# A change to a kernel

A Trainium2 kernel in raw Bass. Each change is traced through the code before it is run; then its result is given, and at the end why.

## The inputs

From the reference program:

~~~python
D_MODEL = 2048
BATCH = 1
SEQ = 256
DEPTH = 1
PLE_DIM = 256
MIX_WIDTH = D_MODEL
HG_KEY = 128
HG_VAL = 128
HG_WIDTH = MIX_WIDTH // 2
HG_HEADS = HG_WIDTH // HG_KEY
ATT_HEAD_DIM = 128
ATT_WIDTH = MIX_WIDTH - HG_WIDTH
ATT_HEADS = ATT_WIDTH // ATT_HEAD_DIM
DILATED_BRANCHES = ((128, 1), (512, 4), (2048, 16))
ATT_BLOCK = 128
CHUNK = 64
D_FF = 5632
CONV_WIDTH = 3
EPS = 1e-6
IN_SIZES = (HG_WIDTH, HG_WIDTH, HG_WIDTH, HG_WIDTH, ATT_WIDTH, ATT_WIDTH, ATT_WIDTH)
IN_COLS = sum(IN_SIZES)
Q_BLOCK = 128
MIX_WIDTH_2 = D_MODEL
DIFF_HEADS = 4
DIFF_QK_DIM = 128
DIFF_V_DIM = 2 * DIFF_QK_DIM
DIFF_WIDTH = DIFF_HEADS * DIFF_V_DIM
GMLP_CHUNK = 128
GMLP_GROUPS = 8
GMLP_GROUP_DIM = 128
GMLP_WIDTH = GMLP_GROUPS * GMLP_GROUP_DIM
IN_DIM = 3 * DIFF_HEADS * 2 * DIFF_QK_DIM // 2 * 2 // 2 * 1 + 0
IN_DIM = 2 * (DIFF_HEADS * 2 * DIFF_QK_DIM) + DIFF_WIDTH + 2 * GMLP_WIDTH
NUM_BUCKETS = 32
MAX_DISTANCE = 128
FFN_HIDDEN = ((8 * D_MODEL // 3 + 255) // 256) * 256
def setup_inputs(seed=0):
    out = dict(first_inputs(seed))
    for name, value in second_inputs(seed + 1).items():
        if name != "x":
            out[name + "_2"] = value
    return out
def setup_inputs(seed=0):
    import zlib
    import numpy as np
    out = dict(_drawn_inputs(seed))
    spreads = {}
    factors = {'conv_b': 2.922,
     'ffn_norm_g_2': 2.906,
     'lambda_q1_2': 5.532,
     'lambda_k2_2': 64.0,
     'subln_g_2': 3.622,
     'gmlp_ln_g_2': 5.632,
     'gmlp_ln_b_2': 23.254,
     'gmlp_b_2': 4.703}
    for name, (base, spread) in spreads.items():
        noise = np.random.default_rng([zlib.crc32(name.encode()), seed]).standard_normal(out[name].shape)
        drawn = base * np.exp(spread * noise) if base else spread * noise
        out[name] = __import__('jax').numpy.asarray(drawn.astype(out[name].dtype))
    for name, factor in factors.items():
        out[name] = (out[name] * factor).astype(out[name].dtype)
    return out
~~~

## The kernel

This version passes the check below. Parts that the changes do not touch are left out, as marked.

~~~python
import itertools
from contextlib import ExitStack
import concourse.bass as bass
import numpy as np
from concourse import mybir
ALU = mybir.AluOpType
ACT = mybir.ActivationFunctionType
AX = mybir.AxisListType
F32 = mybir.dt.float32
F32R = mybir.dt.float32r
U32 = mybir.dt.uint32
P = 128
# ... lines 13 to 17 left out
CH = 2048
# ... lines 19 to 31 left out
HALVES = {"out1": 10, "down1": 36, "down1b": 38, "pg1": 40, "out2": 54, "down2": 80, "down2b": 82, "pg2": 84}
# ... lines 33 to 35 left out
H_AFTER = {"out1": "up", "down1": "pg1", "pg1": "in2", "out2": "glu", "down2": "pg2", "pg2": "out"}
# ... lines 37 to 41 left out
SEVEN = {"down2": (3, 5, 7, 9, 11, 13, 15, 17), "down2b": (3, 5, 7, 9, 11, 13, 15, 17)}
SEVEN_BEFORE = {"down2": 0, "down2b": 8}
# ... lines 44 to 48 left out
PHASES = [("in1", 7, 8, 4), ("out1", 2, 8, 4), ("pe1", 1, 2, 1), ("up", 11, 8, 4), ("down1", 1, 22, 11),
          ("down1b", 1, 22, 11), ("pe2", 1, 2, 1), ("pg1", 2, 8, 4), ("in2", 5, 8, 4), ("out2", 2, 8, 4),
          ("glu", 11, 8, 4), ("down2", 1, 22, 11), ("down2b", 1, 22, 11), ("pg2", 2, 8, 4)]
OUT_PIECES = [(0, 0, 1024), (0, 1024, 1024), (1, 0, 512), (1, 512, 512), (1, 1024, 512)]
FIRST_HALVES = 5
RAW = 4
# ... lines 55 to 69 left out
def in_turn(ph, i):
    return ph == "out2" or ph in ("pg1", "in2", "glu", "pg2") and isinstance(i, int) and i == 0
def stream_plan():
    plan, chunk, group, used = {}, 0, 0, [0] * RAW
    last = [None] * RAW
    for name, iters, body, per in PHASES:
        uses = [len(range(s, body, RAW)) for s in range(RAW)]
        back = [[RAW] * body for _ in range(2)]
        for i in range(iters):
            for j in range(body):
                c = chunk + i * body + j
                if last[j % RAW] is not None:
                    back[min(i, 1)][j] = min(back[min(i, 1)][j], c - last[j % RAW])
                last[j % RAW] = c
        plan[name] = dict(iters=iters, body=body, per=per, chunk=chunk, group=group,
                          used=list(used), uses=uses, back=back)
        chunk += iters * body
        group += 2 * IN1_ROWS if name == "in1" else 0
        used = [u + iters * n for u, n in zip(used, uses)]
    return plan
def two_blocks_program(nc: bass.Bass, t: dict, out: bass.AP):
    plan = stream_plan()
    ctx = ExitStack()
    with ctx:
# ... lines 94 to 96 left out
        def sem(name):
            if name not in sems:
                sems[name] = ctx.enter_context(nc.semaphore(name))
            return sems[name]
        raw = [sb(f"raw{i}", [P, CH]) for i in range(RAW)]
# ... lines 102 to 205 left out
        sums = [xw(4096 + 1536 * n, 1536) for n in range(2)]
        sums_low = [xa_r[:, 4096 + 1536 * n:4096 + 1536 * (n + 1)] for n in range(2)]
        sums_high = {"down2": xa_r[:, 0:1536], "down2b": ff_r[:, 0:1536]}
        form_slots = {"down2": [xw(1536 + 1024 * n, 1024) for n in range(2)], "down2b": [ffw(1536 + 1024 * n, 1024) for n in range(2)]}
        form_factors = {"down2": [xa_r[:, 1536 + 1024 * n:1536 + 1024 * (n + 1)] for n in range(2)],
                        "down2b": [ff_r[:, 1536 + 1024 * n:1536 + 1024 * (n + 1)] for n in range(2)]}
        first_product = {"down2": xw(3584, 512), "down2b": ffw(3584, 512)}
        product_sums = {ph: [form_slots[ph][0][:, 0:512], form_slots[ph][0][:, 512:1024]] for ph in SEVEN}
# ... lines 214 to 221 left out
        def staged_half(blocks, a):
            return blocks.rearrange("p (i a k r) -> p a k i r", i=4, a=2, r=32)[:, a]
        def staged_tile(blocks, k):
            return blocks.rearrange("p (i a k r) -> p k a i r", i=4, a=2, r=32)[:, k]
# ... lines 226 to 264 left out
        def chunk_no(ph, i, j):
            return plan[ph]["chunk"] + i * plan[ph]["body"] + j
        def seven_no(ph, c):
            return SEVEN_BEFORE[ph] + SEVEN[ph].index(c)
        def landed_count(ph, j):
            return (plan[ph]["used"][j % RAW] + j // RAW + 1) * 16
        def iterations(eng, ph, body, peel=0, unroll=False, tail=0):
            n = plan[ph]["iters"]
# ... lines 273 to 282 left out
        def steps(by_iteration):
            return lambda i: by_iteration[i]() if isinstance(i, int) and i in by_iteration else None
# ... lines 285 to 289 left out
        def _(sp):
            def weight(w, k0, nk, c0, n):
                return w.rearrange("(k p) n -> p k n", p=P)[:, k0:k0 + nk, bass.ds(c0, n)]
            def load(ph, i, j, src, peeled=True):
                pl = plan[ph]
                s = j % RAW
                c = chunk_no(ph, i, j)
                if not (ph == "in1" and isinstance(i, int) and i == 0 and j < RAW):
                    back = pl["back"][i > 0][j] if isinstance(i, int) else \
# ... lines 299 to 301 left out
                sp.dma_start(raw[s][:, :].rearrange("p (k n) -> p k n", k=k), src).then_inc(sem(f"raw_landed{s}"), 16)
            def columns(ph, mats, width, kts=KT, at=None, order=None, peel=0, column=None, after=None):
                def body(i):
                    for j in range(plan[ph]["body"]):
                        if at and j in at:
                            at[j](i)
                        if ph == "in1" and isinstance(i, int) and i == 0 and j < RAW:
# ... lines 309 to 323 left out
            def first_weights(j, half, landed):
                sp.dma_start(raw[j][:, 1024 * half:1024 * (half + 1)].rearrange("p (k n) -> p k n", k=2),
# ... lines 326 to 378 left out
            def load_down_row(i):
                sp.wait_ge(sem("up_low"), plan["up"]["iters"])
                load_row("down1", t["ln_ffn_post"])
            def load_final_row(i):
                if i == 0:
                    sp.wait_ge(sem("chunks_multiplied"), plan["pg2"]["chunk"])
# ... lines 385 to 395 left out
            def load_second_p(i):
                sp.wait_ge(sem("up_product"), plan["up"]["iters"])
                sp.wait_ge(sem("p_landed"), 96)
                load_p(2, t["p_2"][0, 0].rearrange("(a p) d -> p a d", p=P))
            def put_away(ph):
                no = int(ph[-1])
                sp.wait_ge(sem("pe_read"), 4 * no)
                sp.dma_start(embeds_dram[no - 1], pe_out[ph]).then_inc(sem("pe_stored"), 16)
# ... lines 404 to 407 left out
            def take_back(ph):
                no = int(ph[-1])
                sp.wait_ge(sem("pe_stored"), 16 * no)
                sp.dma_start(pe_back[ph], embeds_dram[no - 1]).then_inc(sem("pe_loaded"), 16)
            def take_first(i):
                sp.wait_ge(sem("chunks_multiplied"), plan["down1"]["chunk"])
                take_back("pe1")
            def take_second():
                sp.wait_ge(sem("h_ready"), H_READY["pg2"] + 4)
                sp.wait_ge(sem("chunks_multiplied"), plan["pg2"]["chunk"])
# ... lines 418 to 432 left out
            def paired(ph, w, c0, at):
                for j in range(plan[ph]["body"]):
# ... lines 435 to 437 left out
                    if j - 2 in SEVEN[ph]:
                        take_forms(ph, j - 2)
            def put_forms(e):
                first = (e - 1) * 1024
                sp.wait_ge(sem("forms_low"), e)
                sp.dma_start(forms_dram[:, first:first + 1024] if isinstance(e, int) else forms_dram[:, bass.ds(first, 1024)],
                             forms[:, :].bitcast(F32)).then_inc(sem("forms_stored"), 16)
            def take_forms(ph, c):
                n, first = SEVEN[ph].index(c), (c // 2 - 1) * 1024
                sp.wait_ge(sem("forms_stored"), 16 * (c // 2))
                sp.wait_ge(sem("chunks_multiplied"), chunk_no(ph, 0, c - 4) + 1 if n >= 2 else plan[ph]["chunk"])
                sp.dma_start(form_factors[ph][n % 2].bitcast(F32), forms_dram[:, first:first + 1024]).then_inc(sem(f"forms_landed{n % 2}"), 16)
            def put_h(i):
                if isinstance(i, int) and i == 0:
# ... lines 452 to 457 left out
            def take_h(i):
                sp.wait_ge(sem("up_summed1"), plan["up"]["iters"])
                for n in range(3):
                    sp.dma_start(h_parts[n], h_dram[n]).then_inc(sem("h_back"), 16)
            def earlier(f):
                return lambda i: None if isinstance(i, int) and i == 0 else f(i)
# ... lines 464 to 480 left out
            def at_step(n, f):
                return lambda i: f() if isinstance(i, int) and i == n else None
# ... lines 483 to 488 left out
            columns("up", [(t["w_up"][0], 0), (t["w_up"][0], FF)], 512, peel=2,
                    at={1: earlier(lambda i: put_up_blocks(i - 1, 0)), 2: earlier(lambda i: take_up_blocks(i - 1, 0)),
                        5: earlier(lambda i: put_up_blocks(i - 1, 1)), 6: put_h},
                    after=lambda i: put_away("pe1") if isinstance(i, int) and i == 0 else None)
            w = t["w_down"][0]
            columns("down1", [(w, 0), (w, 512)], 1024, kts=FT,
                    at={1: lambda i: put_up_blocks(plan["up"]["iters"] - 1, 0), 2: lambda i: take_up_blocks(plan["up"]["iters"] - 1, 0),
                        5: lambda i: put_up_blocks(plan["up"]["iters"] - 1, 1), 6: lambda i: take_up_blocks(plan["up"]["iters"] - 1, 1),
# ... lines 497 to 564 left out
            def glu_fifth(i):
                if isinstance(i, int) and i == 0:
                    take_h_blocks("glu", 2)
                elif not isinstance(i, int) or i >= 3:
                    put_forms(i - 2)
            columns("glu", [(t["ffn_w1_2"][0], 0), (t["ffn_w3_2"][0], 0)], 512, peel=3,
                    at={4: at_step(0, lambda: put_h_blocks("glu", 2)), 5: glu_fifth,
                        6: lambda i: put_h_blocks("glu", 3) if isinstance(i, int) and i == 0 else put_blocks(i),
                        7: lambda i: take_h_blocks("glu", 3) if isinstance(i, int) and i == 0 else take_blocks(i)})
            w = t["ffn_w2_2"][0]
            paired("down2", w, 0,
                   at={6: lambda: put_blocks(plan["glu"]["iters"]), 7: lambda: take_blocks(plan["glu"]["iters"])})
# ... lines 577 to 583 left out
            for no, (a, c0, n) in enumerate(OUT_PIECES):
                sp.wait_ge(sem("out_rows_too"), no + 1)
# ... lines 586 to 607 left out
        def _(pool):
# ... lines 609 to 636 left out
            pool.wait_ge(sem("modulo_ready"), 2)
            then(pool.memset(count, 1.0))
            then(pool.affine_select(out=count[:, 0:P], in_=count[:, 0:P], compare_op=ALU.is_ge, fill=0.0,
                                    base=1 - P, pattern=[[1, P]], channel_multiplier=1))
            for b in range(3):
                then(pool.tensor_tensor(count[:, b * P:(b + 1) * P], count[:, b * P:(b + 1) * P],
                                        modulo if b else mirrored_modulo, ALU.add))
            then(pool.affine_select(out=count[:, P:S], in_=count[:, P:S], compare_op=ALU.is_ge, fill=0.0,
                                    base=0, pattern=[[1, P]], channel_multiplier=-1))
            pool.affine_select(out=count[:, S:S + P], in_=count[:, S:S + P], compare_op=ALU.is_ge, fill=0.0,
                               base=0, pattern=[[-1, P]], channel_multiplier=1).then_inc(sem("masks_ready"), 1)
            def up_products(i):
                pool.wait_ge(sem("up_gate_ready"), i + 1)
                pool.wait_ge(sem("up_conv1"), i * 8 + 8)
                pool.tensor_tensor(ff_sum[1][:, :, :], ff_out[0][:, :, :], ff_out[1][:, :, :], ALU.mult)\
                    .then_inc(sem("up_product"), 1)
                pool.wait_ge(sem("up_high"), i + 1)
                pool.tensor_tensor(g[:, bass.ds(i * 4, 4), S:2 * S], ff_sum[1][:, :, :],
                                   g[:, bass.ds(i * 4, 4), 0:S].bitcast(F32), ALU.subtract).then_inc(sem("up_low"), 1)
            def form_sums(e):
                if not (isinstance(e, int) and e == FORM_TILES[0]):
                    pool.wait_ge(sem("forms_stored"), (e - 1) * 16)
                of = lambda k, a: staged_tile(staged, k)[:, a]
                s1, s2, s3, s4 = [forms_work[:, 512 + P * n:512 + P * (n + 1)].rearrange("p (i r) -> p i r", r=32) for n in range(4)]
                pool.tensor_tensor(s3, of(2, 0), of(2, 1), ALU.subtract)
                pool.tensor_tensor(s1, of(2, 1), of(3, 1), ALU.add).then_inc(sem("forms_summed"), 1)
                pool.wait_ge(sem("forms_summed"), e * 3 - 2)
                pool.tensor_tensor(s2, s1, of(2, 0), ALU.subtract).then_inc(sem("forms_summed"), 1)
                pool.wait_ge(sem("forms_summed"), e * 3 - 1)
                pool.tensor_tensor(s4, of(3, 0), s2, ALU.subtract).then_inc(sem("forms_summed"), 1)
            def form_lows(e):
                pool.wait_ge(sem("forms_high"), e)
                pool.tensor_tensor(forms[:, 512:1024], forms_work[:, 512:1024], forms[:, 0:512].bitcast(F32), ALU.subtract)\
                    .then_inc(sem("forms_low"), 1)
            def glu_lows(i):
                formed = not isinstance(i, int) or i in FORM_TILES
                pool.wait_ge(sem("glu_high"), i + 1)
                if formed:
                    form_sums(i)
                for a in range(2):
                    last = pool.tensor_tensor(in_blocks(g[:, bass.ds(i * 4, 4), S + a * P:S + (a + 1) * P]), staged_half(staged, a),
                                              in_blocks(g[:, bass.ds(i * 4, 4), a * P:(a + 1) * P].bitcast(F32)), ALU.subtract)
# ... lines 679 to 690 stand in the diff
            def high(ph, i, j):
                pl = plan[ph]
                s = j % RAW
                if j >= pl["body"]:
                    s, i, j = j - pl["body"], i + 1, j - pl["body"]
                c = chunk_no(ph, i, j)
                act.wait_ge(sem(f"raw_landed{s}"), (i * pl["uses"][s] + (pl["used"][s] + j // RAW + 1)) * 16)
                if c >= SPLIT if isinstance(c, int) else True:
# ... lines 699 to 708 stand in the diff
                c = chunk_no(ph, i, j)
                act.wait_ge(sem(f"raw_landed{j % RAW}"), (i * pl["uses"][j % RAW] + (pl["used"][j % RAW] + j // RAW + 1)) * 16)
                if c >= SPLIT:
                    act.wait_ge(sem("chunks_multiplied"), c - SPLIT + 1)
                A(w_hi[j % SPLIT][:, 0:1024], raw[j % RAW][:, 0:1024], ACT.Copy).then_inc(sem("first_half_high"), 1)
                A(w_hi[j % SPLIT][:, 1024:2048], raw[j % RAW][:, 1024:2048], ACT.Copy).then_inc(sem("w_hi_ready"), 1)
            def root_table(cell=63):
                A(stat[:, cell:cell + 1], eps[:, 0:1], ACT.Sqrt).then_inc(sem("table_loaded"), 1)
            def token_roots(name):
                at = NORMS[name]
                act.wait_ge(sem("tokens_summed"), NORM_NO[name])
                A(tok[:, at + 10:at + 12], tok[:, at + 8:at + 10], ACT.Sqrt, bias=eps[:, 0:1], scale=1.0 / D)\
                    .then_inc(sem("tokens_rooted"), 1)
            def mixed_square(name, n, gr, chunks, half):
                m = 4 * (name == "down1") + n
                o = square_out[name]
                if n:
                    act.wait_ge(sem("mixed_squared"), 2 * m)
                act.wait_ge(sem("half_multiplied"), half)
                A(o[:, 0:512], bank(2 * gr), ACT.Square, accum_out=sum_at(name, 0, n)).then_inc(sem("mixed_squared"), 1)
                act.wait_ge(sem("chunks_multiplied"), chunks)
                A(o[:, 512:1024], bank(2 * gr + 1), ACT.Square, accum_out=sum_at(name, 1, n)).then_inc(sem("mixed_squared"), 1)
            def row_squares(name, q):
                if q:
                    act.wait_ge(sem("rows_squared"), ROWS_SQUARED[name] + q)
                act.wait_ge(sem("h_ready"), H_READY[name] + q + 1)
                for a in range(2):
                    last = A(square_out[name][:, 512 * a:512 * (a + 1)], row_quad(h_rows, q)[:, a, :], ACT.Square, accum_out=sum_at(name, a, q))
                last.then_inc(sem("rows_squared"), 1)
            def turned_high(ph, q):
                gain, x = FACTORS[ph]
                act.wait_ge(sem("turned"), TURNED[ph] + q + 1)
                src = bank(turn_bank(q), 2)
# ... lines 742 to 758 left out
            def first(f):
                return lambda i: f() if isinstance(i, int) and i == 0 else None
            def stream(ph, at=None, peel=0, unroll=False, tail=0, started=False, late=False):
                at = at or {}
                last = ph == NPH[-1]
                final = (plan[ph]["iters"] - 1, plan[ph]["body"] - 1)
                def body(i):
                    for j in range(plan[ph]["body"]):
                        if not (last and i == plan[ph]["iters"] - 1 and j + SPLIT >= plan[ph]["body"]) \
                                and not (late and (i, j) == final) and not (started and isinstance(i, int) and i == 0 and j == 0):
# ... lines 769 to 773 left out
            act.dma_start(raw[0][:, 0:1024].rearrange("p (k n) -> p k n", k=2),
# ... lines 775 to 784 left out
            def first_high(k, done_):
                c = slice(512 * k, 512 * (k + 1))
                A(w_hi[0][:, c], raw[0][:, c], ACT.Copy).then_inc(sem(done_), 1)
# ... lines 788 to 808 left out
            A(w_hi[1][:, 0:1024], raw[1][:, 0:1024], ACT.Copy).then_inc(sem("first_half_high"), 1)
            x_high_part(6, "factor_high")
            act.wait_ge(sem("raw_landed1"), 16)
            A(w_hi[1][:, 1024:2048], raw[1][:, 1024:2048], ACT.Copy).then_inc(sem("w_hi_ready"), 1)
# ... lines 813 to 837 left out
            def rows(no, dst, gr, f):
                act.wait_ge(sem("chunks_multiplied"), 8 * IN1_ROWS + 4 * no + 4)
# ... lines 840 to 850 left out
            def query_evacuation(no):
                act.wait_ge(sem("chunks_multiplied"), 8 * IN1_ROWS + 4 * no + 4)
                if no:
                    act.wait_ge(sem("blocks_turned"), no)
                for a in range(2):
                    last = A(query_rows[:, a, :], bank(2 * (no % 2) + a), ACT.Copy, scale=tok[:, 4 + a:5 + a])
# ... lines 857 to 921 left out
            def done(ph, i, j):
                return chunk_no(ph, i, j) + 1
# ... lines 924 to 928 left out
            def embed_group(ph, n):
                no = int(ph[-1])
                if n % 2 == 0:
                    act.wait_ge(sem("embed_half"), 2 * (no - 1) + n // 2 + 1)
                else:
                    act.wait_ge(sem("chunks_multiplied"), chunk_no(ph, 0, n // 2) + 1)
# ... lines 935 to 960 left out
            def up_evacuation(i, gr):
                act.wait_ge(sem("chunks_multiplied"), done("up", i, 4 * gr + 3))
                act.wait_ge(sem("up_scale_ready"), 1)
                if isinstance(i, int) and (i, gr) == (0, 0):
# ... lines 965 to 970 left out
            def up_columns(i, gr):
                act.wait_ge(sem("blocks_loaded"), i * 128 + (64 * gr + 64 + 64 * IN1_TURNS))
                if not (isinstance(i, int) and i == 0):
# ... lines 974 to 977 left out
            def affine(ph, gr):
                def f(i):
                    act.wait_ge(sem(f"{ph}_summed{gr}"), i + 1)
                    if not (isinstance(i, int) and i == 0):
# ... lines 982 to 991 left out
            def silu_gate(i):
                act.wait_ge(sem("chunks_multiplied"), done("glu", i, 6 if in_turn("glu", i) else 3))
                act.wait_ge(sem("glu_scale_ready"), 1)
                if not (isinstance(i, int) and i == 0):
# ... lines 996 to 1007 left out
            def earlier_glu(i):
                if not (isinstance(i, int) and i == 0):
# ... lines 1010 to 1013 left out
            def glu_sixth(i):
                if isinstance(i, int) and i == 0:
                    silu_gate(0)
                elif not isinstance(i, int) or i - 1 in FORM_TILES:
                    form_high(i - 1)
            def earlier(f, n=1):
                return lambda i: None if isinstance(i, int) and i < n else f(i - n)
# ... lines 1021 to 1031 left out
            ups = plan["up"]["iters"]
# ... lines 1033 to 1055 left out
            def sigmoid(ph, n):
                act.wait_ge(sem("chunks_multiplied"), done(ph, n // 2, 6 + n if in_turn(ph, n // 2) else 4 * (n % 2) + 3))
# ... lines 1058 to 1071 left out
            def map_evacuation(n):
                act.wait_ge(sem("chunks_multiplied"), done("in2", n // 2, 6 + n if n < 2 else 4 * (n % 2) + 3))
# ... lines 1074 to 1079 left out
            def unit_gelu(gr):
                act.wait_ge(sem("chunks_multiplied"), done("in2", 4, 4 * gr + 3))
# ... lines 1082 to 1092 left out
            def gate_gelu(gr):
                act.wait_ge(sem("chunks_multiplied"), done("in2", 2, 4 * gr + 3))
# ... lines 1095 to 1099 left out
            def diff_values(gr):
                act.wait_ge(sem("chunks_multiplied"), done("in2", 3, 4 * gr + 3))
# ... lines 1102 to 1160 left out
                0: steps({0: lambda: factor_high(0), 1: lambda: row_squares("glu", 1)}),
                2: steps({1: lambda: staged_high("glu", 0)}),
                3: steps({0: lambda: factor_high(1)}),
                4: steps({1: lambda: staged_high("glu", 1)}),
                7: steps({0: lambda: row_squares("glu", 0), 1: lambda: row_squares("glu", 2)})})
            stream("glu", {0: first(lambda: row_squares("glu", 3)),
                           1: first(lambda: (token_roots("glu"), staged_high("glu", 2))), 2: earlier_glu,
                           3: lambda i: staged_high("glu", 3) if isinstance(i, int) and i == 0 else silu_gate(i),
                           6: glu_sixth}, peel=2, tail=1)
            glus = plan["glu"]["iters"]
            def copy_first_product(ph):
                act.wait_ge(sem("chunks_multiplied"), chunk_no(ph, 0, SEVEN[ph][-1]) + 1)
                A(first_product[ph], bank(4), ACT.Copy).then_inc(sem("first_product"), 1)
            stream("down2", unroll=True, at={
                2: lambda i: glu_high(glus - 1),
                SEVEN["down2"][-1]: lambda i: copy_first_product("down2")})
            stream("down2b", unroll=True, at={
                6: lambda i: staged_high("pg2", 0),
                10: lambda i: staged_high("pg2", 1),
                SEVEN["down2b"][-1]: lambda i: copy_first_product("down2b")})
# ... lines 1181 to 1207 left out
            act.wait_ge(sem("chunks_multiplied"), done("pg2", 1, 7))
# ... lines 1209 to 1216 left out
        def _(pe):
# ... lines 1218 to 1254 left out
            def group_free(ph, i, gr):
# ... lines 1256 to 1268 left out
                elif ph == "up" and isinstance(i, int) and i == 0:
# ... lines 1270 to 1272 left out
                elif ph == "down1":
                    pe.wait_ge(sem("up_rows"), plan["up"]["iters"] * 2 + (gr - 1))
                elif ph == "glu" and isinstance(i, int) and i == 0:
                    pe.wait_ge(sem("h_ready"), H_READY["glu"] + 3 + gr)
                elif ph in ("glu", "down2"):
                    n = plan["glu"]["iters"] if ph == "down2" else i
# ... lines 1279 to 1297 left out
            def last_chunks(x, gr, i, j0):
# ... lines 1299 to 1307 left out
                pe.wait_ge(sem("w_lo_ready"), chunk_no(NPH[-1], i, j0 + 1) + 1)
                part_of(j0 + 1, 0, 2, 2).then_inc(sem("half_multiplied"), 1)
                part_of(j0, 1, 0, 4).then_inc(sem("chunks_multiplied"), 1)
                part_of(j0 + 1, 1, 0, 4).then_inc(sem("chunks_multiplied"), 1)
            def stream(ph, x, ready=None, order=None, at=None, middle=None, tail=0, peel=0, unroll=False, inside=None):
                pl = plan[ph]
                per = pl["per"]
                name, base = ready
                def body(i):
                    for j in range(pl["body"]):
# ... lines 1318 to 1329 left out
                        else:
                            pe.wait_ge(sem("w_lo_ready"), chunk_no(ph, i, j) + 1)
# ... lines 1332 to 1334 left out
                        begun = isinstance(i, int) and i == 0
                        rows = ph != "in1" or i >= IN1_ROWS
                        if opening:
# ... lines 1338 to 1348 left out
                            last.then_inc(sem("chunks_multiplied"), 1)
                            continue
                        if ph == NPH[-1] and i == pl["iters"] - 1 and j >= pl["body"] - 2:
# ... lines 1352 to 1374 left out
                        last.then_inc(sem("chunks_multiplied"), 1)
# ... lines 1376 to 1380 left out
            def eight_products(ph, j, hi, lo):
                for gr in range(2):
                    if j == 0:
                        group_free(ph, 0, gr)
                    for a in range(2):
                        for k in range(2):
                            x = g[:, 2 * j + k, :]
                            c = slice((2 * k + gr) * 512, (2 * k + gr + 1) * 512)
                            last = three(2 * gr + a, x[:, a * P:(a + 1) * P], x[:, S + a * P:S + (a + 1) * P], hi[:, c], lo[:, c],
                                         j == 0 and k == 0, j == plan[ph]["body"] - 1 and k == 1)
                        if j == plan[ph]["body"] - 1 and gr != a:
                            last.then_inc(sem("half_multiplied"), 1)
                return last
            def seven_products(ph, j, hi, lo):
                no, n = seven_no(ph, j), SEVEN[ph].index(j)
                begin, end = n == 0, j == SEVEN[ph][-1]
# ... lines 1397 to 1400 left out
                if begin and no:
# ... lines 1402 to 1407 left out
                pe.wait_ge(sem("sums_low"), no + 1)
                hi, lo = sums_high[ph], sums_low[no % 2]
# ... lines 1410 to 1412 left out
            def landed_forms(ph, n):
                before = len(range(n % 2, len(SEVEN["down2"]), 2)) if ph == "down2b" else 0
                return 16 * (before + n // 2 + 1)
            def paired(ph, name):
                for j in range(plan[ph]["body"]):
                    pe.wait_ge(sem(name), j // 2 + 1)
                    pe.wait_ge(sem("w_lo_ready"), chunk_no(ph, 0, j) + 1)
                    products = seven_products if j in SEVEN[ph] else eight_products
                    products(ph, j, w_hi[j % SPLIT][:, :], w_lo[j % SPLIT][:, :]).then_inc(sem("chunks_multiplied"), 1)
            def embedding(ph, after, turned):
                no = int(ph[-1])
                pe.wait_ge(sem("p_ready"), no)
                for j in range(2):
                    pe.wait_ge(sem("w_lo_ready"), chunk_no(ph, 0, j) + 1)
                    hi = w_hi[j][:, :].rearrange("p (k n) -> p k n", k=2)
                    lo = w_lo[j][:, :].rearrange("p (k n) -> p k n", k=2)
                    for c in range(2):
                        if j:
                            pe.wait_ge(sem("pe_read"), 4 * (no - 1) + c + 1)
# ... lines 1432 to 1441 left out
                    last.then_inc(sem("chunks_multiplied"), 1)
# ... lines 1443 to 1497 left out
            def in_runs(z, hd, a):
                blocks = gw(z + 1024 * (hd // 4), 1024).rearrange("p (i a k r) -> p k a i r", i=4, a=2, r=32)[:, hd % 4]
                return blocks[:, a] if a < 2 else blocks
# ... lines 1501 to 1638 left out
            paired("down2", "glu_low")
# ... lines 1640 to 1642 left out
        def _(dve):
# ... lines 1644 to 1649 left out
            def low(ph, i, j):
                pl = plan[ph]
                if j >= pl["body"]:
                    i, j = i + 1, j - pl["body"]
                dve.wait_ge(sem("w_hi_ready"), chunk_no(ph, i, j) + 1)
                V.tensor_tensor(w_lo[j % SPLIT][:, :], raw[j % RAW][:, :], w_hi[j % SPLIT][:, :].bitcast(F32),
                                ALU.subtract).then_inc(sem("w_lo_ready"), 1)
            def low_halves(ph, i, j, no):
                s = j % RAW
                dve.wait_ge(sem("first_half_high"), no)
                V.tensor_tensor(w_lo[j % SPLIT][:, 0:1024], raw[s][:, 0:1024], w_hi[j % SPLIT][:, 0:1024].bitcast(F32),
                                ALU.subtract).then_inc(sem("first_half_low"), 1)
                dve.wait_ge(sem("w_hi_ready"), chunk_no(ph, i, j) + 1)
                V.tensor_tensor(w_lo[j % SPLIT][:, 1024:2048], raw[s][:, 1024:2048], w_hi[j % SPLIT][:, 1024:2048].bitcast(F32),
                                ALU.subtract).then_inc(sem("w_lo_ready"), 1)
# ... lines 1665 to 1722 left out
            def staged_low(ph, q):
# ... lines 1724 to 1726 left out
                if gain is None:
                    for a in range(2):
                        last = V.tensor_tensor(in_blocks(x[:, 4 * q:4 * q + 4, S + a * P:S + (a + 1) * P]), staged_half(h_staged[ph][q], a),
                                               in_blocks(x[:, 4 * q:4 * q + 4, a * P:(a + 1) * P].bitcast(F32)), ALU.subtract)
                else:
                    for k, a in itertools.product(range(4), range(2)):
                        xk = x[:, 4 * q + k, :].rearrange("p (b a i r) -> p b a i r", b=2, a=2, r=32)
                        last = V.scalar_tensor_tensor(xk[:, 1, a], staged_tile(h_staged[ph][q], k)[:, a], c_of(gain, 4 * q + k, 1),
                                                      xk[:, 0, a].bitcast(F32), ALU.mult, ALU.subtract)
                last.then_inc(sem("factor_ready"), 1)
            def gained_low(x, q, src, gain):
                highs[0] += 1
                dve.wait_ge(sem("factor_high"), highs[0])
                for k in range(4):
                    last = V.scalar_tensor_tensor(x[:, 4 * q + k, S:2 * S], src[:, k, :], c_of(gain, 4 * q + k, 1),
                                                  x[:, 4 * q + k, 0:S].bitcast(F32), ALU.mult, ALU.subtract)
                last.then_inc(sem("factor_ready"), 1)
            def low_part(x, q, src):
                highs[0] += 1
                dve.wait_ge(sem("factor_high"), highs[0])
                V.tensor_tensor(x[:, 4 * q:4 * q + 4, S:2 * S], src, x[:, 4 * q:4 * q + 4, 0:S].bitcast(F32),
                                ALU.subtract).then_inc(sem("factor_ready"), 1)
            def first(f):
                return lambda i: f() if isinstance(i, int) and i == 0 else None
            def stream(ph, evac=None, peel=0, at=None, unroll=False, tail=0, started=False, before=None, early=False):
                pl = plan[ph]
# ... lines 1753 to 1755 left out
                def skipped(i, j):
                    late = {"out1": 1, "down1b": 1}.get(ph, 0)
                    return isinstance(i, int) and (i == pl["iters"] - 1 and j >= pl["body"] - late
                                                   or started and i == 0 and j == 0)
                def begun(i, j):
                    return ph == "in1" and isinstance(i, int) and i == 0 and j < 2
                def body(i):
                    for j in range(pl["body"]):
# ... lines 1764 to 1766 left out
                        if early and q == per - 1:
                            dve.wait_ge(sem("chunks_multiplied"), chunk_no(ph, i, j) + 1)
                            evac(i, gr)
                        if not (last and i == pl["iters"] - 1 and j + SPLIT >= pl["body"]):
                            if last and (i, j + SPLIT) == (pl["iters"] - 1, pl["body"] - 1):
# ... lines 1772 to 1776 left out
                        if evac and not early and q == per - 1 and not (last and (i, j) == (pl["iters"] - 1, pl["body"] - 1)):
                            dve.wait_ge(sem("chunks_multiplied"), chunk_no(ph, i, j) + 1)
# ... lines 1779 to 1782 left out
            def slab(ap, i, gr):
                if isinstance(i, int):
# ... lines 1785 to 1799 left out
            def x_low_part(k0, done_):
                for k in (k0, k0 + 1):
                    last = V.scalar_tensor_tensor(xa[:, k, S:2 * S], bank(4, 4)[:, k * S:(k + 1) * S], c_of("ln_mix_pre", k, 1),
                                                  xa[:, k, 0:S].bitcast(F32), ALU.mult, ALU.subtract)
                last.then_inc(sem(done_), 1)
            def first_difference(k, no, ready, done_):
                c = slice(512 * k, 512 * (k + 1))
                dve.wait_ge(sem(ready), no)
                V.tensor_tensor(w_lo[0][:, c], raw[0][:, c], w_hi[0][:, c].bitcast(F32), ALU.subtract).then_inc(sem(done_), 1)
# ... lines 1809 to 1819 left out
            V.tensor_tensor(w_lo[1][:, 0:1024], raw[1][:, 0:1024], w_hi[1][:, 0:1024].bitcast(F32), ALU.subtract)\
# ... lines 1821 to 1824 left out
            V.tensor_tensor(w_lo[1][:, 1024:2048], raw[1][:, 1024:2048], w_hi[1][:, 1024:2048].bitcast(F32), ALU.subtract)\
# ... lines 1826 to 1835 left out
            def x_scale():
# ... lines 1837 to 1841 left out
                V.tensor_tensor(lb[:, 0:8], c_of("lb_logits", 0, 8), c_of("lb_logits", 0, 8), ALU.subtract).then_inc(sem("lb_centered"), 1)
# ... lines 1843 to 1850 left out
            def lower_bounds():
# ... lines 1852 to 1854 left out
                then(V.tensor_tensor(lb[:, 0:8], lb[:, 8:16], lb[:, 8:16], ALU.subtract))
# ... lines 1856 to 1867 left out
            def turn_queries(no):
                dve.wait_ge(sem("rows_read"), no + 1)
                if no:
                    dve.wait_ge(sem("blocks_stored"), 16 * no)
# ... lines 1872 to 1884 left out
            def late_queries():
                dve.wait_ge(sem("chunks_multiplied"), 16)
# ... lines 1887 to 1915 left out
            def relative(l):
# ... lines 1917 to 1921 left out
                if l == 0:
                    d, bc = by_chunk(level_half(0, 0)), by_chunk(b)
                    end = lambda c: bc[:, :, c, CHUNK - 1:CHUNK].broadcast_to([P, HH, CHUNK])
                    sums = suffix.rearrange("p (n c) t -> p n c t", c=2)
                    total = lambda c: sums[:, :, c, CHUNK:CHUNK + 1].broadcast_to([P, HH, CHUNK])
                    dm = by_chunk(level_half(0, 1))
                    V.tensor_tensor(d[:, :, 0, :], end(0), bc[:, :, 0, :], ALU.subtract)
                    V.tensor_tensor(dm[:, :, 0, :], total(0), sums[:, :, 0, 0:CHUNK], ALU.subtract)
                    V.tensor_tensor(dm[:, :, 1, :], total(1), sums[:, :, 1, 0:CHUNK], ALU.subtract)
                    then(V.tensor_tensor(d[:, :, 1, :], end(1), bc[:, :, 1, :], ALU.subtract))
# ... lines 1932 to 1938 left out
                V.tensor_tensor(early, ref, b1, ALU.subtract)
                if m == CHUNK:
                    V.tensor_copy(late, b2)
                    mirrored = by_chunk(level_half(l, 1))
                    sums = suffix.rearrange("p (n c) t -> p n c t", c=2)
                    V.tensor_copy(mirrored[:, :, 1, :], sums[:, :, 1, 0:CHUNK])
                    V.tensor_tensor(mirrored[:, :, 0, :], sums[:, :, 0, CHUNK:CHUNK + 1].broadcast_to([P, HH, CHUNK]),
                                    sums[:, :, 0, 0:CHUNK], ALU.subtract).then_inc(sem("level_rel"), 1)
                    return
                V.tensor_tensor(late, b2, ref, ALU.subtract)
# ... lines 1949 to 1951 left out
                V.tensor_tensor(block_half(chunks, m, 1), s_early, ref, ALU.subtract)
                V.tensor_tensor(block_half(chunks, m, 0), ref, s_late, ALU.subtract).then_inc(sem("level_rel"), 1)
# ... lines 1954 to 2067 left out
            def embed_parts(n):
                dve.wait_ge(sem("p_high"), n)
                for a in range(2):
                    last = V.tensor_tensor(in_blocks(p_x[:, :, S + a * P:S + (a + 1) * P]), staged_half(p_in[n - 1], a),
                                           in_blocks(p_x[:, :, a * P:(a + 1) * P].bitcast(F32)), ALU.subtract)
# ... lines 2073 to 2101 left out
            def turn_up(i, gr):
                dve.wait_ge(sem("up_rows"), i * 2 + (gr + 1))
                if isinstance(i, int) and (i, gr) == (0, 0):
# ... lines 2105 to 2119 left out
            def earlier_tap(gr, tap):
                return lambda i: None if isinstance(i, int) and i == 0 else convolve(i - 1, gr, tap)
# ... lines 2122 to 2124 left out
            ups = plan["up"]["iters"]
# ... lines 2126 to 2155 left out
            then(V.tensor_tensor(lam[:, 4:5], lam[:, 3:4], lam[:, 2:3], ALU.subtract))
# ... lines 2157 to 2224 left out
            def diff_low(q):
# ... lines 2226 to 2228 left out
                for k in range(4):
                    last = V.scalar_tensor_tensor(g[:, 4 * q + k, S:2 * S], bank(4 + 2 * q, 2)[:, k * S:(k + 1) * S],
                                                  c_of("subln_g_2", k % 2, 1), g[:, 4 * q + k, 0:S].bitcast(F32), ALU.mult, ALU.subtract)
# ... lines 2232 to 2252 left out
                23: lambda: map_sums(1, d1, 24),
                24: lambda: (map_sums(2, d0, 16), map_inverses(), normalized(d1, 40, S)),
                25: lambda: (gate_mean(), normalized(d0, 32, P), difference(d0), difference(d1).then_inc(sem("diff_probs"), 1)),
                26: standardize,
                27: gate_gain,
                28: gate_shift,
                30: add_bias,
                34: normed_diff,
                37: lambda: diff_low(0),
                38: lambda: (diff_low(1), factor_product(0))}))
            def add_rows(ph, n, gr):
                hq = row_quad(h_rows, n)
                V.tensor_tensor(hq, hq, halves_of(bank(2 * gr, 2)), ALU.add).then_inc(sem("h_ready"), 1)
            stream("out2", lambda i, gr: add_rows("out2", 2 * i + gr, gr), unroll=True, early=True,
                   at={0: steps({0: lambda: factor_low(0)}), 2: steps({0: lambda: factor_product(1), 1: lambda: staged_low("glu", 0)}),
                       3: steps({0: lambda: factor_low(1)}), 4: steps({1: lambda: staged_low("glu", 1)}),
                       6: lambda i: turn_h("glu", 2 * i), 7: lambda i: turn_h("glu", 2 * i + 1)})
            def glu_product(i, gr):
                if gr == 0:
                    return
                dve.wait_ge(sem("glu_gate_ready"), i + 1)
                dve.wait_ge(sem("blocks_turned"), i + BEFORE_GLU)
                for a in range(2):
                    last = V.scalar_tensor_tensor(glu_rows[:, a, :], bank(2 + a), tok[:, NORMS["glu"] + 12 + a:NORMS["glu"] + 13 + a],
                                                  glu_gate[:, a, :], ALU.mult, ALU.mult)
                last.then_inc(sem("glu_product"), 1)
                dve.wait_ge(sem("glu_product"), i + 1)
                if not (isinstance(i, int) and i == 0):
                    dve.wait_ge(sem("glu_low"), i)
                dve.wait_ge(sem("blocks_stored"), i * 16 + 16 * BEFORE_GLU)
                for a in range(2):
                    last = V.transpose(block_columns(block_turned, a), glu_rows[:, a, :].rearrange("p (k j c) -> p k j c", k=4, c=32))
                last.then_inc(sem("blocks_turned"), 1)
# ... lines 2286 to 2304 stand in the diff
                dve.wait_ge(sem("sums_high"), no + 1)
                V.tensor_tensor(sums_low[no % 2], sums[no % 2], sums_high[ph].bitcast(F32), ALU.subtract).then_inc(sem("sums_low"), 1)
            def block_of(n, a):
                return h_rows[:, a, 512 * n:512 * (n + 1)]
            def merge_products(ph, n):
                dve.wait_ge(sem("first_product"), 1 + n // 2)
                u, u3 = product_sums[ph]
                V.tensor_tensor(block_of(n, 0), block_of(n, 0), first_product[ph], ALU.add)
                then(V.tensor_tensor(u, first_product[ph], bank(6), ALU.add))
                V.tensor_tensor(u3, u, bank(7), ALU.add)
                then(V.tensor_tensor(u, u, bank(5), ALU.add))
            def add_products(ph, n):
                u, u3 = product_sums[ph]
                V.tensor_tensor(block_of(n + 1, 0), block_of(n + 1, 0), u, ALU.add)
                V.tensor_tensor(block_of(n, 1), block_of(n, 1), u3, ALU.add)
                then(V.tensor_tensor(block_of(n + 1, 1), block_of(n + 1, 1), u3, ALU.add))
                V.tensor_tensor(block_of(n + 1, 1), block_of(n + 1, 1), bank(5), ALU.add).then_inc(sem("products_read"), 1)
                dve.wait_ge(sem("products_read"), 1 + n // 2)
            def add_pair(ph, n):
                dve.wait_ge(sem("half_multiplied"), HALVES[ph] + 1)
                for gr in range(2):
                    if gr:
                        dve.wait_ge(sem("chunks_multiplied"), chunk_no(ph, 0, plan[ph]["body"]))
                    hq = row_quad(h_rows, n + gr)
                    V.tensor_tensor(hq, hq, halves_of(bank(2 * gr, 2)), ALU.add).then_inc(sem("h_ready"), 1)
            def paired(ph, n, at):
                done_at = SEVEN[ph][-1]
                for j in range(plan[ph]["body"]):
                    if j == plan[ph]["body"] - 1:
                        add_pair(ph, n)
# ... lines 2335 to 2346 stand in the diff
                        add_products(ph, n)
                    if j in at:
                        at[j]()
            paired("down2", 0, {})
            paired("down2b", 2, {3: lambda: turn_h("pg2", 0), 6: lambda: staged_low("pg2", 0), 7: lambda: turn_h("pg2", 1),
                                 10: lambda: staged_low("pg2", 1), 21: lambda: (turn_h("pg2", 2), turn_h("pg2", 3))})
            def final_gain(n):
                dve.wait_ge(sem("h_ready"), H_READY["out"] + n + 1)
                if n == 0:
                    dve.wait_ge(sem("gain_row_landed"), 16 * GAIN_ROW_NO["out"])
                gain = gain_row["out"][:, 512 * n:512 * (n + 1)].rearrange("p (o c) -> p o c", o=1).broadcast_to([P, 2, 512])
                return V.tensor_tensor(row_quad(final_rows, n), row_quad(h_rows, n), gain, ALU.mult)
            stream("pg2", lambda i, gr: gate("pg2", 2 * i + gr) if (i, gr) != (1, 1) else None,
                   at={0: steps({1: lambda: final_gain(0)}), 2: steps({1: lambda: final_gain(1)}),
                       1: steps({0: lambda: staged_low("pg2", 2)}), 3: steps({0: lambda: staged_low("pg2", 3)}), 6: steps({1: lambda: final_gain(2)})}, unroll=True)
            at = NORMS["out"]
            for a in range(2):
                dve.wait_ge(sem("last_sigmoid"), a + 1)
                g3 = sigmoids["pg2"][1][:, 512 * a:512 * (a + 1)]
                then(V.tensor_tensor(g3, g3, pe_rows["pe2"][3][:, 512 * a:512 * (a + 1)], ALU.mult))
                hq = row_quad(h_rows, 3)[:, a, :]
                V.tensor_tensor(hq, hq, g3, ALU.add).then_inc(sem("last_added"), 1)
                dve.wait_ge(sem("last_added"), a + 1)
                V.tensor_tensor(row_quad(final_rows, 3)[:, a, :], hq, gain_row["out"][:, 1536:2048], ALU.mult)\
                    .then_inc(sem("final_gained"), 1)
                dve.wait_ge(sem("rows_squared"), ROWS_SQUARED["out"] + 3)
                dve.wait_ge(sem("last_squared"), a + 1)
                V.tensor_reduce(tok[:, at + 8 + a:at + 9 + a], tok[:, at + 4 * a:at + 4 * a + 4], AX.X, ALU.add)\
                    .then_inc(sem("tokens_summed"), 1)
                dve.wait_ge(sem("tokens_rooted"), NORM_NO["out"] + a)
                dve.wait_ge(sem("final_gained"), a + 1)
                V.reciprocal(tok[:, at + 12 + a:at + 13 + a], tok[:, at + 10 + a:at + 11 + a]).then_inc(sem("out_scale_ready"), 1)
                dve.wait_ge(sem("out_scale_ready"), a + 1)
# ... lines 2380 to 2403 left out
~~~

## The check

Each version is built for the chip and then run in the instruction-level simulator with its race detector on. The run must end, and the outputs must be finite and agree with the reference within bounds. A version can fail by a data race, a semaphore race, a deadlock, NaN or inf, wrong values, a read of memory that it has not written, or a refusal by the build. The simulator fills memory that was never written with NaN and refuses most reads of bytes that still belong to an earlier tile.

## Change 1, to the kernel above

~~~diff
--- before.py
+++ after.py
@@ -679,12 +679,23 @@
                 last.then_inc(sem("glu_low"), 1)
                 if formed:
                     form_lows(i)
+            def early_sums(ph, c):
+                no = seven_no(ph, c)
+                pool.wait_ge(sem(f"raw_landed{c % RAW}"), landed_count(ph, c))
+                n = SEVEN[ph].index(c)
+                pool.wait_ge(sem("chunks_multiplied"), chunk_no(ph, 0, c - 4) + 1 if n >= 2 else plan[ph]["chunk"])
+                blocks = raw[c % RAW][:, :].rearrange("p (k b n) -> p b k n", k=2, b=2)
+                pool.tensor_tensor(sums[no % 2][:, 0:1024].rearrange("p (k n) -> p k n", k=2), blocks[:, 1],
+                                raw[c % RAW][:, 0:1024].rearrange("p (k n) -> p k n", k=2), ALU.subtract).then_inc(sem("early_sums"), 1)
             iterations(pool, "up", up_products)
             pool.wait_ge(sem("bias_landed"), 64)
             pool.memset(bias[0:CHUNK, :, S - CHUNK:S], NEG).then_inc(sem("bias_masked"), 1)
             pool.wait_ge(sem("ws_landed"), 16)
             pool.memset(ws_in[0:CHUNK, :, CHUNK:P], 0.0).then_inc(sem("ws_masked"), 1)
             iterations(pool, "glu", glu_lows, peel=2, tail=2)
+            for ph in SEVEN:
+                for c in SEVEN[ph]:
+                    early_sums(ph, c)
         @block.scalar
         def _(act):
             A = nc.scalar.activation
@@ -699,10 +710,10 @@
                     act.wait_ge(sem("chunks_multiplied"), c - SPLIT + 1)
                 seven = ph in SEVEN and i == 0 and j in SEVEN[ph]
                 if seven:
-                    act.wait_ge(sem("sums"), 3 * seven_no(ph, j) + 2)
+                    act.wait_ge(sem("sums"), 2 * seven_no(ph, j) + 1)
                 A(w_hi[j % SPLIT][:, :], raw[s][:, :], ACT.Copy).then_inc(sem("w_hi_ready"), 1)
                 if seven:
-                    act.wait_ge(sem("sums"), 3 * seven_no(ph, j) + 3)
+                    act.wait_ge(sem("sums"), 2 * seven_no(ph, j) + 2)
                     A(sums_high[ph], sums[seven_no(ph, j) % 2], ACT.Copy).then_inc(sem("sums_high"), 1)
             def high_halves(ph, i, j):
                 pl = plan[ph]
@@ -2286,19 +2297,11 @@
             stream("glu", glu_product, peel=1,
                    at={0: first(lambda: row_sums("glu")), 1: first(lambda: (norm_scale("glu"), staged_low("glu", 2))),
                        3: first(lambda: staged_low("glu", 3))})
-            def early_sums(ph, c):
-                no = seven_no(ph, c)
-                dve.wait_ge(sem(f"raw_landed{c % RAW}"), landed_count(ph, c))
-                n = SEVEN[ph].index(c)
-                dve.wait_ge(sem("chunks_multiplied"), chunk_no(ph, 0, c - 4) + 1 if n >= 2 else plan[ph]["chunk"])
-                blocks = raw[c % RAW][:, :].rearrange("p (k b n) -> p b k n", k=2, b=2)
-                V.tensor_tensor(sums[no % 2][:, 0:1024].rearrange("p (k n) -> p k n", k=2), blocks[:, 1],
-                                raw[c % RAW][:, 0:1024].rearrange("p (k n) -> p k n", k=2), ALU.subtract).then_inc(sem("sums"), 1)
             def late_sums(ph, c):
                 no, r, t_ = seven_no(ph, c), raw[c % RAW], sums[seven_no(ph, c) % 2]
-                dve.wait_ge(sem("sums"), 3 * no + 1)
+                dve.wait_ge(sem("early_sums"), no + 1)
                 V.tensor_tensor(r[:, 512:1024], r[:, 1536:2048], t_[:, 0:512], ALU.subtract).then_inc(sem("sums"), 1)
-                dve.wait_ge(sem("sums"), 3 * no + 2)
+                dve.wait_ge(sem("sums"), 2 * no + 1)
                 V.tensor_tensor(t_[:, 1024:1536], r[:, 1024:1536], r[:, 512:1024], ALU.subtract).then_inc(sem("sums"), 1)
             def low_sums(ph, c):
                 no = seven_no(ph, c)
@@ -2335,12 +2338,8 @@
                     low(ph, 0, j + SPLIT)
                     if j + SPLIT in SEVEN[ph]:
                         low_sums(ph, j + SPLIT)
-                    if j == 0:
-                        early_sums(ph, 3)
                     if j + 3 in SEVEN[ph]:
                         late_sums(ph, j + 3)
-                    if j + 4 in SEVEN[ph] and j:
-                        early_sums(ph, j + 4)
                     if j == done_at:
                         merge_products(ph, n)
                     if j == done_at + 1:
~~~

### Trace

1. The hunks, in order.
 - Hunk 1 (pool): adds `early_sums(ph, c)` on the Pool queue. It reads `raw[c % RAW]`, writes `sums[no % 2][:, 0:1024]`, waits on `raw_landed*` and `chunks_multiplied`, and increments a new semaphore `early_sums`. Sixteen calls (8 for `down2`, 8 for `down2b`) follow `iterations(pool, "glu", glu_lows, peel=2, tail=2)`.
 - Hunk 2 (act): the `sums` thresholds in `high` change from 3no+2 and 3no+3 to 2no+1 and 2no+2.
 - Hunk 3 (dve): drops the Vector `early_sums`. `late_sums` waits `early_sums` >= no+1, then `sums` >= 2no+1.
 - Hunk 4 (dve): drops the calls at j == 0 and at j + 4 in the Vector `paired`.

2. Semaphore counts. `sums` now gets two increments per chunk, both from `late_sums`. For no = 0 they take it to 1 and 2; the act side waits 1 before copying `raw` and 2 before copying `sums`. For no = 7 they give 15 and 16, against waits of 15 and 16. For no = 15 they give 31 and 32. `early_sums` reaches no+1 after the Pool instruction for no, and only Pool increments it. The counts agree.

3. Operands. `blocks[:, 1]` is columns 512:1024 and 1536:2048 as [128, 2, 512]. The second input is 0:1024 in the same shape, and so is the output. All three are in SBUF, so the rule that GpSimd cannot touch PSUM (the Trainium skill, PSUM page) is not met here. The operation is a plain subtract, as in `form_lows`. Legal.

4. Does Pool overwrite `sums[no % 2]` too early? Its last users are the act copy, `low_sums` (`sums_low` is the same memory), and the PE product of no-2. For c = 7, n = 2, the wait is `chunk_no(ph, 0, 3) + 1`, which means chunk 3, no = 0, is multiplied. The PE took `sums_low` >= 1 before that product, and `low_sums` took `sums_high` >= 1. For c = 17 the wait names chunk 13, no = 5, the same slot as no = 7. For `down2b`, c = 3, all of `down2` is multiplied. The slot is free each time.

5. Is the in-place write `r[:, 512:1024]` ordered behind Pool's read of the same columns? `dve.wait_ge(sem("early_sums"), no + 1)` stands before it, and the increment is on the Pool instruction. By the Trainium skill (GPSIMD reference, completion), that fires once all eight cores are done. Closed. The reload of the slot needs the `low` of chunk c, which lies behind `late_sums` and `high`, so Pool's read is covered too.

6. Position on the Pool queue. The first `early_sums("down2", 3)` comes only after the last `glu_lows`. `plan["glu"]["iters"]` is 11, so the last call is i = 10, and it begins with `pool.wait_ge(sem("glu_high"), i + 1)`, i.e. 11. Who supplies the eleventh increment? On act, `stream("down2", unroll=True, at={2: lambda i: glu_high(glus - 1), ...})`: `glu_high(10)` is issued at step j = 2 of `down2`. The `glu` stream itself handles earlier iterations at step 2 (`earlier_glu`).

7. What does act issue before step 2 of `down2`? The call line inside the act stream is left out, but its lookahead can be fixed from printed lines. The guard is `j + SPLIT >= plan[ph]["body"]` for the last phase, and `high` remaps `if j >= pl["body"]` to the next iteration; both are needed only when `high` is called with j + SPLIT. The Vector side matches with `low(ph, 0, j + SPLIT)`.

8. The value of SPLIT. Its definition is left out. `w_hi[0]` and `w_hi[1]` both exist. `embedding` indexes `w_hi[j]` for j in 0, 1, with a phase body of 2, and the next phase starts again at `w_hi[0]`. So SPLIT divides 2 and exceeds 1: SPLIT = 2.

9. Running act through `down2` by hand:
 - j = 0: high(2), not in SEVEN.
 - j = 1: high(3). 3 is in `SEVEN["down2"]` with no = 0, so `act.wait_ge(sem("sums"), 1)`.
 - j = 2: only here `glu_high(10)`, whether it stands before or after high(4).
 Act is stopped at j = 1 until `sums` reaches 1.

10. Who raises `sums` to 1? Vector, `paired("down2", 0, {})`, j = 0: `if j + 3 in SEVEN[ph]: late_sums(ph, 3)`, whose first line waits `early_sums` >= 1. The Vector increments that used to come from `early_sums(ph, 3)` at j == 0 are gone. `early_sums` >= 1 comes only from Pool, behind `glu_lows(10)`.

11. The ring is then:
 - act at high(down2, 3) waits `sums` >= 1, from Vector `late_sums(3)`.
 - Vector waits `early_sums` >= 1, from Pool.
 - Pool at `glu_lows(10)` waits `glu_high` >= 11, from act.
 - act's `glu_high(10)` stands behind its own wait at high(3).
 Each queue is held in order by its wait. No DMA or PE increment feeds `sums`, `early_sums` or, as far as printed, `glu_high`.

12. Could `glu_high` reach 11 earlier? Iteration i of Pool waits i + 1, so it is one increment per `glu_high` call, and the call for 10 is printed only in `down2`. The SP queue puts and takes the last blocks at steps 6 and 7 of `down2` (`put_blocks(plan["glu"]["iters"])`, `take_blocks(...)`), so the staged data for it arrives inside `down2`. With the old code, Vector made the early difference itself without waiting for `glu_low`; the PE needs `glu_low` >= 11 only at j = 20 (`j // 2 + 1`). That slack is what the Pool placement removes.

13. Remaining places. Later early sums would find Pool idle and their slot waits sound (step 4), and in `down2b` no `glu_lows` precedes them. No race or wrong threshold was found in steps 2 to 5.

14. Weighing. The data ordering and counts are sound, while the ring in step 11 does not depend on timing. It is met at chunk 3 of `down2`, before any output is written. One inference is the act lookahead of 2, which steps 7 and 8 support. The forecast is a run that stops with act, Vector and Pool waiting on each other.

Verdict before the run: it deadlocks (chance of passing: 4 in 100).

### Result

The version deadlocked.

~~~text
DeadlockException: Deadlock detected!
simulate(): machine quiescent with 56 timeline(s) still parked — deadlock:
  core 0 I-1015: parked on SemWait { wait: SyncWait { sync_type: semaphore, id: 113, ant_name: Some("w_lo_ready"), wait_mode: sem_ge_imm, wait_value: Some(372), wait_reg: None }, receive_overhead_ns: 0 }
  core 0 I-12881: parked on SemWait { wait: SyncWait { sync_type: semaphore, id: 164, ant_name: Some("early_sums"), wait_mode: sem_ge_imm, wait_value: Some(1), wait_reg: None }, receive_overhead_ns: 7 }
  core 0 I-1476: parked on SemWait { wait: SyncWait { sync_type: semaphore, id: 160, ant_name: Some("glu_high"), wait_mode: sem_ge_imm, wait_value: Some(11), wait_reg: None }, receive_overhead_ns: 35 }
[cut]
~~~

## Trying a fix

Step 11's ring: Vector is parked on `early_sums` 1 and Pool on `glu_high` 11. `down2` begins at chunk 368, so `w_lo_ready` 372 needs the low part of its chunk 3. Only no = 0 must precede the last `glu_lows`; later sums follow act's step 2.

~~~diff
--- before.py
+++ after.py
@@ -671,4 +671,6 @@
             def glu_lows(i):
                 formed = not isinstance(i, int) or i in FORM_TILES
+                if isinstance(i, int) and i == plan["glu"]["iters"] - 1:
+                    early_sums("down2", SEVEN["down2"][0])
                 pool.wait_ge(sem("glu_high"), i + 1)
                 if formed:
@@ -696,5 +698,6 @@
             for ph in SEVEN:
                 for c in SEVEN[ph]:
-                    early_sums(ph, c)
+                    if seven_no(ph, c):
+                        early_sums(ph, c)
         @block.scalar
         def _(act):
~~~

Chunk 3's sum then needs only its load and the end of `glu`, so act passes high(3) and reaches `glu_high(10)`. Its blocks need the SP's step 7, behind chunk 2, which PE reached. Counts and order stay: sixteen calls, no = 0 first. Risks are a left-out use of the `sums` columns during Vector's last `glu_product`, now possibly concurrent, and a tail index that is not an int; both look unlikely. Chance of passing: 87 in 100.

The patched version passed the check.

The pass confirms that the ring is cured; the patched version was not run on a chip. All sixteen sums stay on Pool, though the last `glu_lows` now stands behind chunk 3's load and the end of `glu`. "Needs only its load and the end of `glu`" is false: `glu_lows(9)` still precedes it on Pool. The SP's wait on chunk 2 and the integer tail index were guessed from left-out lines.

## Why change 1 failed

The rule is that each queue stops at its own waits, so an increment must not be placed behind a wait that depends on it. Before the change Vector made the early difference itself, and no `sums` increment of `down2` hung on the last `glu_lows`. A chip would be harmed: the Trainium skill's hang page lists an unsatisfiable set of semaphore waits as a cause of hangs (not run).

The trace in hindsight. The trace's forecast was right, and steps 9 to 11 decided it. Step 13 is false as worded: "in `down2b` no `glu_lows` precedes them". The loop `for ph in SEVEN` follows `iterations(pool, "glu", glu_lows, ...)`, so in the failing version all eleven precede both phases. In the patched version one sum stands before the last of them; by `down2b` they are merely finished. Steps 7 and 8 inferred SPLIT = 2 with the call line and the definition left out. The message bears it out: Vector stopped at step 0 after `low(ph, 0, j + SPLIT)`, and the wait on `w_lo_ready` for chunk 2 had been passed but not the one for chunk 3.

To carry over. When work moves to another engine's queue, list the waits already ahead of it there, and check that none needs an increment that, directly or through other queues, comes only after the moved work's result.
